# A change to a kernel

A Trainium2 kernel in raw Bass. Each change is traced through the code before it is run; then its result is given, and at the end why.

## The inputs

From the reference program:

~~~python
D_MODEL = 2048
BATCH = 1
SEQ = 256
DEPTH = 1
PLE_DIM = 256
MIX_WIDTH = D_MODEL
HG_KEY = 128
HG_VAL = 128
HG_WIDTH = MIX_WIDTH // 2
HG_HEADS = HG_WIDTH // HG_KEY
ATT_HEAD_DIM = 128
ATT_WIDTH = MIX_WIDTH - HG_WIDTH
ATT_HEADS = ATT_WIDTH // ATT_HEAD_DIM
DILATED_BRANCHES = ((128, 1), (512, 4), (2048, 16))
ATT_BLOCK = 128
CHUNK = 64
D_FF = 5632
CONV_WIDTH = 3
EPS = 1e-6
IN_SIZES = (HG_WIDTH, HG_WIDTH, HG_WIDTH, HG_WIDTH, ATT_WIDTH, ATT_WIDTH, ATT_WIDTH)
IN_COLS = sum(IN_SIZES)
MEM_LEN = 256
HEAD_DIM = 128
N_CONV_GROUPS = 4
CONV_W = N_CONV_GROUPS * HEAD_DIM
CONV_K = 31
N_FOX_HEADS = 8
FOX_W = N_FOX_HEADS * HEAD_DIM
N_MEM_HEADS = 4
MEM_W = N_MEM_HEADS * HEAD_DIM
MIX_W = CONV_W + FOX_W + MEM_W
Q_BLOCK = 128
FORGET_BIAS_INIT = 2.0
D_IN = 3 * CONV_W + 4 * FOX_W + N_FOX_HEADS + 2 * MEM_W
_drawn_inputs = setup_inputs
def setup_inputs(seed=0):
    out = dict(first_inputs(seed))
    for name, value in second_inputs(seed + 1).items():
        if name != "x":
            out[name + "_2"] = value
    return out
def setup_inputs(seed=0):
    import zlib
    import numpy as np
    out = dict(_drawn_inputs(seed))
    spreads = {}
    factors = {'conv_b': 3.489,
     'mem_2': 3.391,
     'norm_g_2': 4.972,
     'mem_norm_g_2': 8.0,
     'b_f_2': 64.0,
     'conv_b_2': 39.043,
     'conv_ln_g_2': 42.152,
     'conv_ln_b_2': 171.871,
     'w_mem_kv_2': 3.228}
    for name, (base, spread) in spreads.items():
        noise = np.random.default_rng([zlib.crc32(name.encode()), seed]).standard_normal(out[name].shape)
        drawn = base * np.exp(spread * noise) if base else spread * noise
        out[name] = __import__('jax').numpy.asarray(drawn.astype(out[name].dtype))
    for name, factor in factors.items():
        out[name] = (out[name] * factor).astype(out[name].dtype)
    return out
~~~

## The kernel

This version passes the check below. Parts that the changes do not touch are left out, as marked.

~~~python
from contextlib import ExitStack
import numpy as np
import concourse.bass as bass
from concourse import mybir
F32 = mybir.dt.float32
F32R = mybir.dt.float32r
BF16 = mybir.dt.bfloat16
U8 = mybir.dt.uint8
ALU = mybir.AluOpType
ACT = mybir.ActivationFunctionType
AX_X = mybir.AxisListType.X
P = 128
T = 256
D = 2048
KT = D // P
HEADS = 8
MEM_HEADS = 4
GROUPS = 4
TAPS = 31
# ... lines 20 to 27 left out
PARTS = 3
FOX_ROWS = 2 * PARTS * HEADS
QUARTERS = 4
# ... lines 31 to 40 left out
G_FOX, U_FOX = 258, 208
# ... lines 42 to 46 left out
V = {}
# ... lines 48 to 53 left out
        V[name] = at
        at += n
    return at
N_VEC = _vector_columns()
class Chain:
    def __init__(self, eng, sem):
        self.eng, self.sem, self.base, self.j = eng, sem, 0, 0
    def link(self, ins):
        self.j += 1
        ins.then_inc(self.sem, 1)
        self.eng.wait_ge(self.sem, self.base + self.j)
    def enter(self, i, per):
        self.start, self.per = self.base + self.j, per
        self.base, self.j = self.start + i * per, 0
    def leave(self, n):
        assert self.j == self.per, f"{self.sem}: {self.j} steps in the loop's body, {self.per} stated"
        self.base, self.j = self.start + n * self.per, 0
def build(nc, a, out):
    with ExitStack() as ctx:
        def sem(name):
            return ctx.enter_context(nc.semaphore(name))
# ... lines 75 to 88 left out
        vec = sb("vec", [P, N_VEC])
        ident = sb("ident", [P, P])
        ones = sb("ones", [P, P])
        bfox = sb("bfox", [FOX_ROWS, 1])
# ... lines 93 to 95 left out
        rstd = sb("rstd", [P, T])
        acc = sb("acc", [P, T])
        cols = sb("cols", [P, 32])
# ... lines 99 to 101 left out
        mult = sb("mult", [P, 3 * P], BF16)
# ... lines 103 to 108 left out
        act_a = sb("act_a", [P, KT, 2 * T], F32R)
# ... lines 110 to 173 left out
        upad = work2("upad", [P, GROUPS, TAPS - 1 + T])
        uc = work2("uc", [P, GROUPS, T])
        usq = work2("usq", [P, GROUPS, T])
# ... lines 177 to 181 left out
        sg_c = work2("sg_c", [P, GROUPS, T])
# ... lines 183 to 185 left out
        fgx = work2("fgx", [P, T])
        fge = work2("fge", [P, T])
        fvtok = work2("fvtok", [P, 2, P])
        fs = work2("fs", [P, 4 * P])
        fpT = work2("fpT", [P, 4 * P])
        fo = work2("fo", [P, T])
        zf = work2("zf", [FOX_ROWS, T])
        z1 = work2("z1", [FOX_ROWS, T])
        z2 = work2("z2", [FOX_ROWS, T])
        one8 = work2("one8", [FOX_ROWS, T])
        fox_rows = work2("fox_rows", [FOX_ROWS, 2 * HEADS + 2 + PARTS])
        cc = work2("cc", [FOX_ROWS, T])
        cpos = work2("cpos", [FOX_ROWS, T // 2])[:, :].bitcast(BF16)
        cneg = work2("cneg", [FOX_ROWS, T // 2])[:, :].bitcast(BF16)
        cpart = [work2(f"cpart{n}", [FOX_ROWS, T // 2])[:, :].bitcast(BF16) for n in range(2)]
# ... lines 201 to 206 left out
        ps_lev = ctx.enter_context(nc.psum_tensor("ps_lev", [P, 2, 2, T], F32))
        ps_sc = ctx.enter_context(nc.psum_tensor("ps_sc", [P, 2 * T], F32))
        ps_t = ctx.enter_context(nc.psum_tensor("ps_t", [P, 2 * T], F32))
# ... lines 210 to 214 left out
        def s(name):
            if name not in S:
                S[name] = sem(name)
            return S[name]
# ... lines 219 to 235 left out
        def step(name, n):
            kind, before = steps[name]
# ... lines 238 to 242 left out
        def wait(eng, name, n):
            if not (isinstance(n, int) and n == 0):
                eng.wait_ge(s(name), n)
        def output_made(eng, g, o, last, before):
            eng.wait_ge(*((w_used, g + 1) if o == last else (part_made, before + o + 1)))
# ... lines 248 to 263 left out
        def column(name, i, n=1):
            return vec[:, bass.ds(V[name] + i, n)]
        @block.sync
        def _(sp):
# ... lines 268 to 279 left out
            def constant(dst, name, done="consts_in"):
                full = tuple(slice(None) for _ in dst.shape)
                sp.dma_start(dst[full], a[name]).then_inc(s(done), 16)
            sp.dma_start(vec[:, 0:KT], a["vec"][:, 0:KT]).then_inc(s("vec_in"), 16)
# ... lines 284 to 290 left out
            sp.dma_start(vec[:, KT:], a["vec"][:, KT:]).then_inc(s("consts_in"), 16)
# ... lines 292 to 303 left out
            for c in range(2 * QUARTERS):
                load(G_OUT + NS + c, a["w_a"][G_OUT + NS + c], (G_OUT + NS + c) % NS)
                dst, src, done = (mem_again, "memT", "mem_back") if c < QUARTERS else (h, "xT", "x_back")
                q = quarter(c % QUARTERS)
                sp.dma_start(dst[:, q, :], a[src][:, q, :]).then_inc(s(done), 16)
# ... lines 309 to 317 left out
            sp.dma_start(fox_rows[:, :], a["fox_rows"]).then_inc(s("fox_in"), 16)
# ... lines 319 to 324 left out
        def _(act):
            chain = Chain(act, scalar_step)
            link = chain.link
            def hi(start, i, per, j, cells=KT):
                slot = (start + j) % NS
                act.wait_ge(w_landed[slot], i * (16 * per // NS) + 16 * ((start + j) // NS + 1))
                act.activation(whi[:, slot, 0:cells * P], stage[:, slot, 0:cells * P], ACT.Copy).then_inc(w_hi, 1)
            def evac(u, b, ahead=0):
                act.wait_ge(w_used, u + ahead + 1)
                act.wait_ge(out_free, u + 1)
                act.activation(small[:, b, :], ps[:, b, T:2 * T], ACT.Copy).then_inc(small_ready, 1)
            def inverse_root(t, waits, done):
                act.wait_ge(*waits)
                link(act.activation(t, t, ACT.Ln))
                act.activation(t, t, ACT.Exp, scale=-0.5).then_inc(done, 1)
            def norm(t, name):
                inverse_root(t, event(name + "_ms"), event(name + "_norm")[0])
            def split_hi(dst, src, done, scale=1.0):
                act.activation(dst, src, ACT.Copy, scale=scale).then_inc(step(done, 0)[0] if done in steps else s(done), 1)
            act.wait_ge(out_free, 2)
            act.activation(dummy[:, 1:2], dummy[:, 0:1], ACT.Copy)
            def hi_quarter(g, c):
                part = cells_of(c)
                act.activation(whi[:, g, part], stage[:, g, part], ACT.Copy).then_inc(first_done("hi", c), 1)
# ... lines 349 to 368 left out
            def attention_turned(n):
                wait(act, "p_turned", n + 1)
                act.activation(pT[:, :], ps_t[:, 0:3 * P], ACT.Copy).then_inc(s("pT_ready"), 1)
            def attention_out(n):
                wait(act, "att_out", n + 1)
                act.activation(xs_mix[:, bass.ds(HEADS + n, 1), 0:T], ps_b.unsqueeze(1), ACT.Copy).then_inc(s("att_hi"), 1)
            def recurrence_out(n):
                wait(act, "o_done", n + 1)
                act.activation(xs_mix[:, bass.ds(n, 1), 0:T], osb[:, :].unsqueeze(1), ACT.Copy).then_inc(s("o_hi"), 1)
            def mixers_head(i, before=None, memory=True):
# ... lines 379 to 385 left out
                act.activation(ef[:, :], hfx[:, :], ACT.Exp, scale=-1.0).then_inc(s("hf_exp"), 1)
# ... lines 387 to 391 left out
                act.activation(eq[:, :], hqx[:, :], ACT.Exp, scale=-1.0).then_inc(s("hq_exp"), 1)
# ... lines 393 to 407 left out
                act.activation(vtok[:, :, :], ps_t[:, 0:T].rearrange("p (a b) -> p a b", a=2), ACT.Copy).then_inc(s("vtok_ready"), 1)
# ... lines 409 to 415 left out
                act.activation(sT[:, P:2 * P], ps_cross, ACT.Copy).then_inc(s("cross_ready"), 1)
                wait(act, "att_max", i + 1)
                act.activation(sm[:, 0:P], sm[:, 0:P], ACT.Exp, bias=cols[:, 2:3]).then_inc(s("att_exp"), 1)
                act.activation(sm[:, P:3 * P], sm[:, P:3 * P], ACT.Exp, bias=cols[:, 3:4]).then_inc(s("att_exp"), 1)
# ... lines 420 to 426 left out
                act.activation(avtok[:, :, :], ps_t[:, 0:T].rearrange("p (a b) -> p a b", a=2), ACT.Copy).then_inc(s("avtok_ready"), 1)
                wait(act, "hg_lin", i + 1)
                act.activation(eg[:, :], hgx[:, :], ACT.Exp, scale=-1.0).then_inc(s("hg_exp"), 1)
# ... lines 430 to 477 left out
            def split_gated(pair):
                act.wait_ge(s("gv_done"), pair + 1)
                act.activation(big[:, bass.ds(pair, 1), 0:T], cy[:, 1:2, :], ACT.Copy).then_inc(s("xs_g_hi"), 1)
            def mlp_pairs(i, first=False, last=False):
                for q in range(2):
                    u = U_UP + 4 * i + 2 * q
                    pair = 2 * i + q
# ... lines 485 to 499 left out
                    act.wait_ge(s("gate_conv"), pair + 1)
# ... lines 501 to 507 left out
            def down_pair(i, last=False):
                for j in range(8):
                    if j % 4 == 3:
                        act.wait_ge(w_used, G_DOWN + 8 * i + j + 1)
                        act.wait_ge(out_free, U_DOWN + 2 * i + j // 4 + 1)
                        act.activation(small[:, j // 4, :], ps[:, j // 4, T:2 * T], ACT.Copy).then_inc(small_ready, 1)
# ... lines 514 to 522 left out
            def keep(outputs):
                for o in outputs:
                    output_made(act, G_PE + o // 8, o % 8, 7, o // 8 * 7)
                    act.activation(pe_out[:, o, :], whole_outputs[o % 4], ACT.Copy).then_inc(s("pe_kept"), 1)
            def split_h2(c):
                act.wait_ge(*step("h2_ready", c) if c else (s("h2_first"), 1))
                act.activation(xs_h[:, quarter(c), 0:T], h[:, quarter(c), :], ACT.Copy).then_inc(s("xs_h_hi"), 1)
            keep(range(3))
            norm(rstd[:, :], "y")
# ... lines 532 to 541 left out
            act.activation(dummy[:, 0:1], rstd[:, 0:1], ACT.Sigmoid)
            def split_h3(k):
                act.wait_ge(s("h3_ready"), k + 1)
                act.activation(act_a[:, bass.ds(k, 1), 0:T], h[:, bass.ds(k, 1), :], ACT.Copy,
                               scale=column("norm_g_2", k)).then_inc(s("xs_n_hi"), 1)
# ... lines 547 to 556 left out
            with act.Fori(0, 3) as n:
# ... lines 558 to 560 left out
            for n in range(GROUPS):
# ... lines 562 to 565 left out
                if n == 0:
                    norm(rstd[:, :], "h3")
                else:
                    hi(G_CONV, 0, 0, 2 * n + 4)
                act.wait_ge(s("cv_lin"), n + 1)
                act.activation(ce[:, :], cx[:, 1, :], ACT.Sigmoid).then_inc(s("cv_sig"), 1)
                if n == 0:
                    hi(G_CONV, 0, 0, 4)
            act.wait_ge(s("z_abs"), 1)
            act.activation(z1[:, :], z1[:, :], ACT.Exp, scale=-1.0).then_inc(s("z_exp"), 1)
            act.wait_ge(s("z_exp"), 1)
            act.activation(z1[:, :], z1[:, :], ACT.Ln, bias=1.0).then_inc(s("z_ln"), 1)
            def fox_turned(n):
                wait(act, "fp_turned", n + 1)
                act.activation(fpT[:, 0:3 * P], ps_t[:, 0:3 * P], ACT.Copy).then_inc(s("fpT_ready"), 1)
# ... lines 581 to 607 stand in the diff
            def memory_turned(n):
                act.wait_ge(s("mp_turned"), n + 1)
                act.activation(fpT[:, :], ps_t[:, :], ACT.Copy).then_inc(s("mpT_ready"), 1)
            def memory_out(n):
                act.wait_ge(s("mo_done"), n + 1)
                act.activation(xs_y[:, GROUPS + HEADS + n, 0:T], fo[:, :], ACT.Copy).then_inc(s("mo_hi"), 1)
            for n in range(MEM_HEADS):
                u = U_MEM + 2 * n
                evac(u, 0, G_PG - U_PG)
                hi(G_MEM, 0, 0, 2 * n + 3)
                memory_turned(n - 1) if n else fox_turned(HEADS - 1)
                if n == 2:
                    norm(mu[:, :], "uc")
                evac(u + 1, 1, G_PG - U_PG)
# ... lines 622 to 624 left out
                for t in range(2):
                    act.activation(fs[:, t * T:t * T + T], ps_sc[:, t * T:t * T + T], ACT.Exp, bias=cols[:, 20 + t:21 + t],
                                   accum_out=cols[:, 22 + t:23 + t]).then_inc(s("mem_exp"), 1)
                act.wait_ge(s("mg_lin"), n + 1)
                act.activation(fge[:, :], fgx[:, :], ACT.Exp, scale=-1.0).then_inc(s("mg_exp"), 1)
                act.wait_ge(s("mv_turned"), n + 1)
                act.activation(fvtok[:, :, :], ps_b.rearrange("p (a b) -> p a b", a=2), ACT.Copy).then_inc(s("mvtok_ready"), 1)
            act.wait_ge(s("cl_ready"), GROUPS)
            act.activation(usq[:, :, :], uc[:, :, :], ACT.Sigmoid).then_inc(s("cl_sig"), 1)
            for k in range(GROUPS):
                evac(U_CG + k, k % 2, G_CG - U_CG)
                hi(G_CG, 0, 0, k + 3)
                if k == 0:
                    memory_turned(MEM_HEADS - 1)
                    act.wait_ge(s("cs_ready"), 1)
                    act.activation(xs_cv[:, :, 0:T], uc[:, :, :], ACT.Copy).then_inc(s("xs_cv_hi"), 1)
# ... lines 641 to 643 left out
                act.activation(usq[:, k, :], sg_c[:, k, :], ACT.Sigmoid).then_inc(s("cg_sig"), 1)
            for k in range(GROUPS):
                act.wait_ge(s("yc_ready"), k + 1)
                split_hi(xs_y[:, k, 0:T], usq[:, k, :], "xs_yc_hi")
            hi(G_PW, 0, 0, 3)
            with act.Fori(0, 3) as i:
# ... lines 650 to 660 left out
        def _(dve):
            chain = Chain(dve, vector_step)
            link = chain.link
            def lo(start, i, per, j, cells=KT):
                dve.wait_ge(w_hi, i * per + (start + j + 1))
                slot = (start + j) % NS
                part = slice(0, cells * P)
                dve.tensor_tensor(wlo[:, slot, part], stage[:, slot, part], whi[:, slot, part].bitcast(F32),
                                  ALU.subtract).then_inc(w_lo, 1)
            def add(u, b, dst=None):
                dve.wait_ge(small_ready, u + 1)
                dve.tensor_tensor(tmp[:, b, :] if dst is None else dst, ps[:, b, 0:T], small[:, b, :],
                                  ALU.add).then_inc(out_free, 1)
            def scaled(u, b, dst, done, by=None, factor=None):
                dve.wait_ge(out_free, u + 3)
                by = rstd[:, :] if by is None else by
                if factor is None:
                    dve.tensor_tensor(dst, tmp[:, b, :], by, ALU.mult).then_inc(s(done), 1)
                else:
                    dve.scalar_tensor_tensor(out=dst, in0=tmp[:, b, :], scalar=factor, in1=by,
                                             op0=ALU.mult, op1=ALU.mult).then_inc(s(done), 1)
            def logistic(e, exp_done, n):
                dve.wait_ge(s(exp_done), n)
                link(dve.tensor_scalar(e, e, LARGE, 1.0, ALU.min, ALU.add))
                link(dve.reciprocal(e, e))
# ... lines 686 to 688 left out
            def lo_quarter(g, c):
                part = cells_of(c)
                dve.wait_ge(*first_count("hi", g, c))
                dve.tensor_tensor(wlo[:, g, part], stage[:, g, part], whi[:, g, part].bitcast(F32),
                                  ALU.subtract).then_inc(first_done("lo", c), 1)
# ... lines 694 to 719 left out
            def mem_lo(half):
                for k in range(half * KT // 2, (half + 1) * KT // 2):
                    dve.wait_ge(*step("xs_mem_hi", k + 1))
                    dve.scalar_tensor_tensor(out=xs_mem[:, k, T:2 * T], in0=mem_raw[:, k, :],
                                             scalar=column("mem_norm_g_2", k), in1=xs_mem[:, k, 0:T].bitcast(F32),
                                             op0=ALU.mult, op1=ALU.subtract).then_inc(s("xs_mem"), 1)
# ... lines 726 to 731 left out
            def attention_split(n):
                wait(dve, "att_hi", n + 1)
                dve.tensor_tensor(xs_mix[:, bass.ds(HEADS + n, 1), T:2 * T], ps_b.unsqueeze(1),
                                  xs_mix[:, bass.ds(HEADS + n, 1), 0:T].bitcast(F32), ALU.subtract).then_inc(s("att_split"), 1)
# ... lines 736 to 738 left out
            def recurrence_split(n):
                wait(dve, "o_hi", n + 1)
                dve.tensor_tensor(xs_mix[:, bass.ds(n, 1), T:2 * T], osb[:, :].unsqueeze(1),
                                  xs_mix[:, bass.ds(n, 1), 0:T].bitcast(F32), ALU.subtract).then_inc(s("mix_done"), 1)
            diag = sT[:, :].rearrange("p (c t) -> p c t", c=3)[:, 0:3:2, :]
            def place_levels(i, levels):
                for n in levels:
# ... lines 746 to 749 left out
                    mask, made = lmask[:, n, :].rearrange("p (c t) -> p c t", c=2), ps_lev[:, n // 2 % 2, n % 2, :]
                    if n == 0:
                        dst, made = diag, made.rearrange("p (c t) -> p c t", c=2)
                    else:
                        m = 2 ** (n - 1)
                        dst, mask = odd(diag, m), odd(mask, m)
                        made = made[:, 0:P].rearrange("p (c b m) -> p c b m", c=2, m=m)
                    dve.copy_predicated(dst, mask, made).then_inc(s("lev_used"), 1)
            def mixers_head(i, before=None, memory=True):
# ... lines 759 to 815 left out
                dve.tensor_scalar(cols[:, 2:4], cols[:, 0:2], -1.0, None, ALU.mult).then_inc(s("att_max"), 1)
# ... lines 817 to 828 left out
                dve.tensor_scalar(sm[:, 0:P], sm[:, 0:P], cols[:, 6:7], None, ALU.mult).then_inc(s("p_ready"), 1)
                dve.tensor_scalar(sm[:, P:3 * P], sm[:, P:3 * P], cols[:, 7:8], None, ALU.mult).then_inc(s("p_ready"), 1)
# ... lines 831 to 862 left out
            def add_first(t, scaled, done):
                dve.wait_ge(*step(scaled, 1))
# ... lines 865 to 894 left out
            def gate(pair):
                conv(2 * pair + 1, 1, "val_conv")
                dve.wait_ge(s("gelu_done"), pair + 1)
                dve.wait_ge(s("val_conv"), pair + 1)
                dve.tensor_tensor(cy[:, 1, :], cy[:, 1, :], gl[:, :], ALU.mult).then_inc(s("gv_done"), 1)
            def split_gated(pair):
                dve.wait_ge(s("xs_g_hi"), pair + 1)
                dve.tensor_tensor(big[:, bass.ds(pair, 1), T:2 * T], cy[:, 1:2, :],
                                  big[:, bass.ds(pair, 1), 0:T].bitcast(F32), ALU.subtract).then_inc(s("xs_g"), 1)
            def mlp_pairs(i, first=False, last=False):
                for q in range(2):
                    u = U_UP + 4 * i + 2 * q
                    pair = 2 * i + q
# ... lines 908 to 940 left out
            for k in range(2):
                dve.wait_ge(s("xs_p_hi"), k + 1)
                dve.tensor_tensor(xs_p[:, k, T:2 * T], p_raw[:, k, :], xs_p[:, k, 0:T].bitcast(F32),
                                  ALU.subtract).then_inc(s("xs_p"), 1)
            down_pair(KT // 2 - 1, last=True)
            def split_h2(c):
                dve.wait_ge(s("xs_h_hi"), c + 1)
                dve.tensor_tensor(xs_h[:, quarter(c), T:2 * T], h[:, quarter(c), :],
                                  xs_h[:, quarter(c), 0:T].bitcast(F32), ALU.subtract).then_inc(s("xs_h"), 1)
# ... lines 950 to 966 left out
            def gated(k, b):
                dve.wait_ge(s("pg_sig"), k + 1)
                link(dve.tensor_tensor(pg_s[:, b:b + 1, :], pg_s[:, b:b + 1, :], pe_out[:, bass.ds(k, 1), :], ALU.mult))
                dve.tensor_tensor(h[:, bass.ds(k, 1), :], h[:, bass.ds(k, 1), :], pg_s[:, b:b + 1, :], ALU.add)\
                   .then_inc(s("h3_ready"), 1)
            def split_h3(k):
                dve.wait_ge(s("xs_n_hi"), k + 1)
                dve.scalar_tensor_tensor(out=act_a[:, bass.ds(k, 1), T:2 * T], in0=h[:, bass.ds(k, 1), :],
                                         scalar=column("norm_g_2", k), in1=act_a[:, bass.ds(k, 1), 0:T].bitcast(F32),
                                         op0=ALU.mult, op1=ALU.subtract).then_inc(s("xs_n"), 1)
            def gate_blocks(i, first=False):
                for j in range(4):
                    k = 4 * i + j
                    add(U_PG + k, j % 2, dst=pg_x[:, j % 2, :])
# ... lines 981 to 986 left out
            with dve.Fori(0, 3) as n:
                chain.enter(n, 4)
                gate_blocks(n + 1)
                chain.leave(3)
            gated(KT - 1, 1)
            split_h3(KT - 1)
            link(dve.memset(upad[:, :, :], 0.0))
            link(dve.memset(one8[:, :], 1.0))
            for n in range(GROUPS):
                u = U_CONV + 2 * n
                add(u, 0)
                if n == 0:
                    dve.wait_ge(*event("h3_summed"))
                    mean_square(ps_b, rstd[:, :], "h3_ms")
                    lo(G_CONV, 0, 0, 3)
                    add(u + 1, 1)
                    dve.wait_ge(s("fox_in"), 3 * 16)
                    dve.tensor_tensor(wfg[:, :, :], wfg[:, :, :],
                                      column("norm_g_2", 0, KT).unsqueeze(2).to_broadcast([P, KT, FOX_ROWS]), ALU.mult).then_inc(s("wfg_ready"), 1)
                    dve.wait_ge(*event("h3_norm"))
                    scaled(u, 0, cx[:, 0, :], "ca_lin")
                    scaled(u + 1, 1, cx[:, 1, :], "cv_lin")
                    lo(G_CONV, 0, 0, 4)
                else:
                    lo(G_CONV, 0, 0, 2 * n + 3)
                    scaled(u, 0, cx[:, 0, :], "ca_lin")
                    add(u + 1, 1)
                    lo(G_CONV, 0, 0, 2 * n + 4)
                    scaled(u + 1, 1, cx[:, 1, :], "cv_lin")
# ... lines 1016 to 1038 stand in the diff
            def fox_split(n):
                wait(dve, "fo_hi", n + 1)
                dve.tensor_tensor(xs_y[:, bass.ds(GROUPS + n, 1), T:2 * T], fo[:, :].unsqueeze(1),
                                  xs_y[:, bass.ds(GROUPS + n, 1), 0:T].bitcast(F32), ALU.subtract).then_inc(s("fo_split"), 1)
            def fox_head(i, before=None):
                u = U_FOX + 4 * i
                add(u, 0)
# ... lines 1046 to 1051 stand in the diff
                add(u + 1, 1)
                lo(G_FOX, i, 4, 4)
                scaled(u + 1, 1, fkT[:, :], "fk2_ready")
                add(u + 2, 0)
                lo(G_FOX, i, 4, 5)
# ... lines 1057 to 1079 stand in the diff
                fox_head(n + 1, n)
                chain.leave(HEADS - 1)
            uc_mean = ps_lev[:, 0, 0, :]
            uc_square = ps_lev[:, 1, 0, :]
            by_mean = mu[:, :].unsqueeze(1).to_broadcast([P, GROUPS, T])
            def memory_gated(n):
                dve.wait_ge(s("mo_ready"), n + 1)
                dve.tensor_tensor(fo[:, :], ps_a, fge[:, :], ALU.mult).then_inc(s("mo_done"), 1)
            def memory_split(n):
                dve.wait_ge(s("mo_hi"), n + 1)
                dve.tensor_tensor(xs_y[:, GROUPS + HEADS + n, T:2 * T], fo[:, :],
                                  xs_y[:, GROUPS + HEADS + n, 0:T].bitcast(F32), ALU.subtract).then_inc(s("mo_split"), 1)
            for n in range(MEM_HEADS):
                u = U_MEM + 2 * n
                if n == 2:
                    dve.wait_ge(*event("usq_summed"))
                    dve.tensor_scalar(mu[:, :], uc_square, 1.0 / (GROUPS * P), EPS, ALU.mult, ALU.add).then_inc(event("uc_ms")[0], 1)
                add(u, 0)
                scaled(u, 0, fqT[:, :], "mq_ready", factor=SCALE)
                lo(G_MEM, 0, 0, 2 * n + 3)
                if n == 3:
                    dve.wait_ge(*event("uc_norm"))
                    link(dve.tensor_tensor(uc[:, :, :], uc[:, :, :], by_mean, ALU.mult))
                    for k in range(GROUPS):
                        dve.tensor_scalar(uc[:, k, :], uc[:, k, :], column("conv_ln_g", k), column("conv_ln_b", k),
# ... lines 1105 to 1108 left out
                link(dve.tensor_reduce(cols[:, 18:20], ps_sc[:, :].rearrange("p (c t) -> p c t", c=2), AX_X, ALU.max))
                dve.tensor_scalar(cols[:, 20:22], cols[:, 18:20], -1.0, None, ALU.mult).then_inc(s("mem_max"), 1)
                scaled(u + 1, 1, fgx[:, :], "mg_lin")
                lo(G_MEM, 0, 0, 2 * n + 4)
                memory_split(n - 1) if n else fox_split(HEADS - 1)
                dve.wait_ge(s("mem_exp"), 2 * n + 2)
                link(dve.reciprocal(cols[:, 24:26], cols[:, 22:24]))
                for t in range(2):
                    dve.tensor_scalar(fs[:, t * T:t * T + T], fs[:, t * T:t * T + T], cols[:, 24 + t:25 + t], None,
                                      ALU.mult).then_inc(s("mp_ready"), 1)
                logistic(fge[:, :], "mg_exp", n + 1)
                link(dve.tensor_tensor(fge[:, :], fge[:, :], fgx[:, :], ALU.mult))
                if n == 0:
                    dve.wait_ge(*event("uc_summed"))
                    link(dve.tensor_scalar(mu[:, :], uc_mean, 1.0 / (GROUPS * P), None, ALU.mult))
                    link(dve.tensor_tensor(uc[:, :, :], uc[:, :, :], by_mean, ALU.subtract))
                    dve.tensor_tensor(usq[:, :, :], uc[:, :, :], uc[:, :, :], ALU.mult).then_inc(s("usq_ready"), 1)
            dve.wait_ge(s("cl_sig"), 1)
            dve.tensor_tensor(uc[:, :, :], uc[:, :, :], usq[:, :, :], ALU.mult).then_inc(s("cs_ready"), 1)
            for k in range(GROUPS):
                add(U_CG + k, k % 2)
                scaled(U_CG + k, k % 2, sg_c[:, k, :], "cg_lin")
                lo(G_CG, 0, 0, k + 3)
                if k == 1:
                    memory_gated(MEM_HEADS - 1)
                    dve.wait_ge(s("xs_cv_hi"), 1)
                    dve.tensor_tensor(xs_cv[:, :, T:2 * T], uc[:, :, :], xs_cv[:, :, 0:T].bitcast(F32),
                                      ALU.subtract).then_inc(s("xs_cv"), 1)
# ... lines 1137 to 1140 left out
            for k in range(GROUPS + 1):
                if k < GROUPS:
                    output_made(dve, G_PW, k, GROUPS - 1, 14)
                    dve.tensor_tensor(usq[:, k, :], whole_outputs[k], sg_c[:, k, :], ALU.mult).then_inc(s("yc_ready"), 1)
                if k:
                    dve.wait_ge(s("xs_yc_hi"), k)
                    dve.tensor_tensor(xs_y[:, k - 1, T:2 * T], usq[:, k - 1, :], xs_y[:, k - 1, 0:T].bitcast(F32),
                                      ALU.subtract).then_inc(s("xs_yc"), 1)
# ... lines 1149 to 1170 left out
        def _(pool):
            chain = Chain(pool, pool_step)
            link = chain.link
            def halve(t, n, dst, done):
# ... lines 1175 to 1177 left out
                pool.tensor_tensor(dst, t[:, 0, :], t[:, 1, :], ALU.add).then_inc(event(done)[0], 1)
# ... lines 1179 to 1209 left out
            def squares_and_gain(count, tile, sq, ready, done, gain):
                link(pool.memset(acc[:, :], 0.0))
                total = acc[:, :].unsqueeze(1)
                with pool.Fori(0, count) as i:
                    chain.enter(i, 1)
# ... lines 1215 to 1217 left out
                    if gain is not None:
                        g = column(gain, i).unsqueeze(2).to_broadcast([P, 1, T])
                        pool.tensor_tensor(tile(i), tile(i), g, ALU.mult).then_inc(step(done + "_gain", 0)[0], 1)
                    pool.wait_ge(*step(done + "_acc", i + 1))
                    chain.leave(count)
# ... lines 1223 to 1225 left out
            squares_and_gain(KT, lambda i: mixed[:, bass.ds(i, 1), :], sq1[:, :].unsqueeze(1),
                             lambda i: pool.wait_ge(out_free, U_OUT + i + 3), "mixed", "ln_mix_post")
            def residual(t, name):
                by_norm = rstd[:, :].unsqueeze(1).to_broadcast([P, KT // QUARTERS, T])
# ... lines 1230 to 1245 left out
            def token_norm(i):
                for q in range(4):
                    n = 4 * i + q
                    pool.wait_ge(out_free, U_UP + n + 3)
                    wait(pool, "gate_conv" if q % 2 == 0 else "val_conv", 2 * i + q // 2)
                    pool.tensor_tensor(upb[:, q % 2, 2:T + 2], tmp[:, q % 2, :], rstd[:, :], ALU.mult).then_inc(s("up_ready"), 1)
            token_norm(0)
            pool.wait_ge(*event("mem_norm"))
            pool.tensor_tensor(mkv[:, :, :], mkv[:, :, :], rstd_mem[:, :].unsqueeze(1).to_broadcast([P, HEADS, T]),
                               ALU.mult).then_inc(s("mkv_ready"), 1)
            with pool.Fori(0, FT // 2 - 1) as n:
                token_norm(n + 1)
            squares_and_gain(KT, lambda i: y[:, bass.ds(i, 1), :], sq2[:, :].unsqueeze(1),
                             lambda i: pool.wait_ge(out_free, U_DOWN + i + 3), "y", "ln_ffn_post")
            pool.wait_ge(*event("y_norm"))
# ... lines 1261 to 1285 stand in the diff
            link(pool.tensor_tensor(usq[:, 0:2, :], usq[:, 0:2, :], usq[:, 2:4, :], ALU.add))
            pool.tensor_tensor(usq[:, 0, :], usq[:, 0, :], usq[:, 1, :], ALU.add).then_inc(event("usq_sum")[0], 1)
            pool.wait_ge(*event("h3_ms"))
            squares_and_gain(KT - 1, lambda i: h4[:, bass.ds(i, 1), :], sq4[:, 0:1, :],
                             lambda i: pool.wait_ge(s("h4_ready"), i + 1), "h4", "final_g")
            pool.wait_ge(s("h4_last_sq"), 1)
            link(pool.tensor_tensor(h4[:, KT - 1, :], h4[:, KT - 1, :],
                                    column("final_g", KT - 1).to_broadcast([P, T]), ALU.mult))
            pool.wait_ge(*step("h4_gain", KT - 1))
            pool.wait_ge(*event("h4_norm"))
            by_norm = rstd[:, :].unsqueeze(1).to_broadcast([P, KT // QUARTERS, T])
            last = quarter(QUARTERS - 1)
            pool.tensor_tensor(o_out[:, last, :], h4[:, last, :], by_norm, ALU.mult).then_inc(s("o_last"), 1)
        @block.tensor
        def _(pe):
# ... lines 1301 to 1304 left out
            def cells(slot, bank, xs, order, opens=True, closes=True, ready=None):
                for n, c in enumerate(order):
                    if ready is not None:
# ... lines 1308 to 1313 left out
            def whole(start, i, per, j, u, bank, xs, order=tuple(range(KT)), ready=None):
                await_block(start, i, per, j, u)
                cells((start + j) % NS, bank, xs, order, ready=ready).then_inc(w_used, 1)
            def column_sums(dst, srcs, waits, done):
                for n, src in enumerate(srcs):
                    pe.wait_ge(*waits(n))
                    ins = pe.matmul(dst, ones[:, :], src, start=n == 0, stop=n == len(srcs) - 1)
                ins.then_inc(event(done)[0], 1)
            def turn(dst, src, done, inc=1):
                ins = pe.transpose(dst, src, ident[:, :])
                if inc:
                    ins.then_inc(s(done), 1)
            def masked_scores(q, k, terms):
                for t, (c0, c1) in enumerate(((0, P), (P, 3 * P))):
                    rows, n = slice(t * P, t * P + P), c1 - c0
                    for m, (l, r) in enumerate(terms(rows, n)):
# ... lines 1330 to 1332 left out
            def weighted(dst, v, pt):
                pe.matmul(dst, v[:, 0, :], pt[:, 0:T], start=True, stop=False)
                return pe.matmul(dst[:, P:T], v[:, 1, :], pt[:, T:3 * P], start=False, stop=True)
# ... lines 1336 to 1365 left out
            def mixers_head(i, before=None, memory=True):
# ... lines 1367 to 1369 left out
                def first_whole(g, u, b):
# ... lines 1371 to 1376 left out
                    cells(g, b, act_a, range(KT), ready=ready).then_inc(w_used, 1)
# ... lines 1378 to 1385 left out
                else:
# ... lines 1387 to 1390 left out
                    cells(2, b, act_a, range(KT // 2, KT), opens=False).then_inc(w_used, 1)
# ... lines 1392 to 1410 left out
                if first:
# ... lines 1412 to 1414 left out
                    cells((start + 6) % NS, b, act_a, range(3 * KT // 4, KT), opens=False).then_inc(w_used, 1)
# ... lines 1416 to 1433 left out
            half = len(early) // 2
# ... lines 1435 to 1458 left out
            for j in range(2):
                whole(G_UP, 0, 0, j, U_UP + j, j % 2, act_a, ready=None if j else lambda c: pe.wait_ge(s("xs_u"), c + 1))
# ... lines 1461 to 1463 left out
            cells((G_UP + 2) % NS, 0, act_a, range(KT // 2, KT), opens=False).then_inc(w_used, 1)
# ... lines 1465 to 1480 left out
            def parts(g, outs, last, per, xs, kept=None):
                pe.wait_ge(w_lo, g + 1)
                for o in outs:
                    if kept is not None and kept + o >= len(whole_outputs):
                        pe.wait_ge(s("pe_kept"), kept + o - len(whole_outputs) + 1)
                    place = whole_outputs[o % len(whole_outputs)]
                    for c in range(per):
                        cell = slice((o * per + c) * P, (o * per + c + 1) * P)
# ... lines 1489 to 1498 left out
            for j in range(4):
                whole(G_PG, 0, 0, j, U_PG + j, j % 2, xs_h,
                      ready=None if j else lambda c: pe.wait_ge(s("xs_h"), c * QUARTERS // KT + 1))
            with pe.Fori(0, 3) as i:
                for j in range(4):
                    whole(G_PG + 4, i, 4, j, U_PG + 4 + 4 * i + j, j % 2, xs_h)
            late = KT - 2
            for j in range(2):
                await_block(G_CONV, 0, 0, j, U_CONV + j)
                cells((G_CONV + j) % NS, j, act_a, range(late), closes=False,
                      ready=None if j else lambda c: pe.wait_ge(s("xs_n"), c + 1))
            for j in range(2):
                cells((G_CONV + j) % NS, j, act_a, range(late, KT), opens=False,
                      ready=None if j else lambda c: pe.wait_ge(s("xs_n"), c + 1)).then_inc(w_used, 1)
            column_sums(ps_b, [acc[:, :]], lambda n: step("h3_acc", KT), "h3_summed")
            for j in range(2, 2 * GROUPS):
                whole(G_CONV, 0, 0, j, U_CONV + j, j % 2, act_a)
            pe.wait_ge(s("wfg_ready"), 1)
            for k in range(KT):
                ins = pe.matmul(ps_t[0:FOX_ROWS, 0:T], wfg[:, k, :], h[:, k, :], start=k == 0, stop=k == KT - 1)
            ins.then_inc(s("fl_ready"), 1)
            def fox_turned(n):
                wait(pe, "fp_ready", 2 * n + 2)
                for c in range(3):
                    turn(ps_t[:, c * P:(c + 1) * P], fs[:, c * P:(c + 1) * P], "fp_turned", c == 2)
            def fox_out(n):
                wait(pe, "fvtok_ready", n + 1)
                wait(pe, "fpT_ready", n + 1)
                weighted(ps_a, fvtok, fpT).then_inc(s("fo_ready"), 1)
# ... lines 1528 to 1546 stand in the diff
            fox_head(0)
            with pe.Fori(0, HEADS - 1) as n:
                fox_head(n + 1, n)
            def memory_turned(n):
                pe.wait_ge(s("mp_ready"), 2 * n + 2)
                for t in range(2):
                    for m in range(2):
                        turn(ps_t[:, m * T + t * P:m * T + t * P + P], fs[:, t * T + m * P:t * T + m * P + P],
                             "mp_turned", t and m)
            def memory_out(n):
                pe.wait_ge(s("mvtok_ready"), n + 1)
                pe.wait_ge(s("mpT_ready"), n + 1)
                wait(pe, "mo_done", n)
                pe.matmul(ps_a, fvtok[:, 0, :], fpT[:, 0:T], start=True, stop=False)
                pe.matmul(ps_a, fvtok[:, 1, :], fpT[:, T:2 * T], start=False, stop=True).then_inc(s("mo_ready"), 1)
            column_sums(ps_lev[:, 0, 0, :], [sg_c[:, 2, :]], lambda n: event("uc_sum"), "uc_summed")
            pe.wait_ge(s("mkv_ready"), 1)
            for n in range(MEM_HEADS):
                u = U_MEM + 2 * n
                whole(G_MEM, 0, 0, 2 * n, u, 0, act_a)
                memory_turned(n - 1) if n else fox_turned(HEADS - 1)
                whole(G_MEM, 0, 0, 2 * n + 1, u + 1, 1, act_a)
# ... lines 1569 to 1575 left out
                if n == 1:
                    column_sums(ps_lev[:, 1, 0, :], [usq[:, 0, :]], lambda n: event("usq_sum"), "usq_summed")
            for k in range(GROUPS):
                whole(G_CG, 0, 0, k, U_CG + k, k % 2, act_a)
# ... lines 1580 to 1584 left out
            parts(G_PW, range(GROUPS), GROUPS - 1, GROUPS, xs_cv)
            pe.wait_ge(s("fo_split"), HEADS)
            pe.wait_ge(s("mo_split"), MEM_HEADS)
            order = tuple(range(GROUPS, KT)) + tuple(range(GROUPS))
            with pe.Fori(0, 4) as i:
                for j in range(4):
                    whole(G_OUT2, i, 4, j, U_OUT2 + 4 * i + j, j % 2, xs_y, order,
                          ready=None if j else lambda c: c == 0 and pe.wait_ge(s("xs_yc"), GROUPS))
            column_sums(ps_a, [acc[:, :], sq4[:, 1, :]],
                        lambda n: (s("h4_last_sq"), 1) if n else step("h4_acc", KT - 1), "h4_summed")
def kernel(**inputs):
# ... lines 1596 to 1626 left out
    bfox = np.tile(get["b_f_2"].reshape(HEADS), 2 * PARTS).reshape(FOX_ROWS, 1)
    fox_rows = np.zeros((2, PARTS, HEADS, 2 * HEADS + 2 + PARTS), f32)
# ... lines 1629 to 1632 left out
    fox_rows = fox_rows.reshape(FOX_ROWS, -1)
    cw = np.stack([vector(x) for x in (*get["conv_w"][0], get["conv_b"][0])], axis=2)
    cw = np.stack([cw[:, :FT], cw[:, FT:]], axis=2).reshape(P, 8 * FT)
    taps = np.stack([vector(x) for x in get["conv_w_2"][0]], axis=2).reshape(P, GROUPS * TAPS)
    vec = np.concatenate([
# ... lines 1638 to 1669 left out
~~~

## The check

Each version is built for the chip and then run in the instruction-level simulator with its race detector on. The run must end, and the outputs must be finite and agree with the reference within bounds. A version can fail by a data race, a semaphore race, a deadlock, NaN or inf, wrong values, a read of memory that it has not written, or a refusal by the build. The simulator fills memory that was never written with NaN and refuses most reads of bytes that still belong to an earlier tile. The race detector takes semaphore waits and drains, with what follows from them, as order. Queue order serves between TensorE's matmuls and transposes, except in the row-tile case below; on another engine it does not order a compute instruction's write after an earlier compute instruction's read, whatever the distance. It also counts as data races, when nothing orders them, two engines on one PSUM bank and 32-partition quadrant, reads included; two matmuls from different row tiles of one tiling mode into one bank and quadrant; and two Pool instructions in which different Q7 cores both read or both write the same 16 partitions, the cores being counted from each operand's start partition. A wait on an engine's compute instruction covers its earlier compute instructions. Most reads of SBUF or PSUM bytes last written under another tensor's name are refused, padding included.

## Change 1, to the kernel above

~~~diff
--- before.py
+++ after.py
@@ -581,27 +581,53 @@
             def fox_out(n):
                 wait(act, "fo_done", n + 1)
                 act.activation(xs_y[:, bass.ds(GROUPS + n, 1), 0:T], fo[:, :].unsqueeze(1), ACT.Copy).then_inc(s("fo_hi"), 1)
+            def tap_column(tap, k):
+                return vec[:, bass.ds(V["taps"] + k * TAPS + tap, 1)]
+            def first_taps():
+                act.wait_ge(s("u_ready"), GROUPS)
+                for k in range(GROUPS):
+                    act.activation(uc[:, k, :], upad[:, k, 0:T], ACT.Identity, scale=tap_column(0, k),
+                                   bias=column("conv_b_2", k)).then_inc(s("product_made"), 1)
+            def tap_products(i, j):
+                made = (sg_c, usq)[j % 2]
+                if not (isinstance(i, int) and j <= 2):
+                    act.wait_ge(s("product_added"), i * 8 + 2 * (j - 2))
+                for k in range(GROUPS):
+                    act.activation(made[:, k:k + 1, :], upad[:, k:k + 1, bass.ds(4 * i + j, T)], ACT.Copy,
+                                   scale=tap_column(4 * i + j, k)).then_inc(s("product_made"), 1)
             def fox_head(i, before=None):
                 u = U_FOX + 4 * i
                 evac(u, 0, G_PG - U_PG)
                 hi(G_FOX, i, 4, 3)
-                if before is not None:
-                    fox_turned(before)
+                if before is None:
+                    first_taps()
+                else:
+                    tap_products(before, 3)
                 evac(u + 1, 1, G_PG - U_PG)
                 hi(G_FOX, i, 4, 4)
+                if before is None:
+                    tap_products(0, 1)
+                else:
+                    fox_turned(before)
+                    tap_products(before, 4)
                 evac(u + 2, 0, G_PG - U_PG)
                 hi(G_FOX, i, 4, 5)
-                if before is not None:
+                if before is None:
+                    tap_products(0, 2)
+                else:
                     fox_out(before)
-                wait(act, "fox_max", i + 1)
-                act.activation(fs[:, 0:P], fs[:, 0:P], ACT.Exp, bias=cols[:, 10:11], accum_out=cols[:, 12:13]).then_inc(s("fox_exp"), 1)
-                act.activation(fs[:, P:3 * P], fs[:, P:3 * P], ACT.Exp, bias=cols[:, 11:12], accum_out=cols[:, 13:14]).then_inc(s("fox_exp"), 1)
+                    tap_products(before, 5)
                 evac(u + 3, 1, G_PG - U_PG)
                 hi(G_FOX, i, 4, 6)
                 wait(act, "fg_lin", i + 1)
                 act.activation(fge[:, :], fgx[:, :], ACT.Exp, scale=-1.0).then_inc(s("fg_exp"), 1)
                 wait(act, "fv_turned", i + 1)
                 act.activation(fvtok[:, :, :], ps_b.rearrange("p (a b) -> p a b", a=2), ACT.Copy).then_inc(s("fvtok_ready"), 1)
+                wait(act, "fox_max", i + 1)
+                act.activation(fs[:, 0:P], fs[:, 0:P], ACT.Exp, bias=cols[:, 10:11], accum_out=cols[:, 12:13]).then_inc(s("fox_exp"), 1)
+                act.activation(fs[:, P:3 * P], fs[:, P:3 * P], ACT.Exp, bias=cols[:, 11:12], accum_out=cols[:, 13:14]).then_inc(s("fox_exp"), 1)
+                if before is not None:
+                    tap_products(before, 6)
             fox_head(0)
             with act.Fori(0, HEADS - 1) as n:
                 fox_head(n + 1, n)
@@ -1016,23 +1042,24 @@
                 dve.wait_ge(s("cv_sig"), n + 1)
                 dve.wait_ge(s("ca_lin"), n + 1)
                 dve.tensor_tensor(upad[:, n, TAPS - 1:], cx[:, 0, :], ce[:, :], ALU.mult).then_inc(s("u_ready"), 1)
-            dve.wait_ge(s("fl_ready"), 1)
-            link(dve.tensor_tensor(zf[:, :], ps_t[0:FOX_ROWS, 0:T], rstd[0:FOX_ROWS, :], ALU.mult))
-            link(dve.tensor_scalar(zf[:, :], zf[:, :], bfox[:, 0:1], None, ALU.add))
-            link(dve.tensor_scalar(z1[:, :], zf[:, :], -1.0, None, ALU.mult))
-            dve.tensor_tensor(z1[:, :], zf[:, :], z1[:, :], ALU.max).then_inc(s("z_abs"), 1)
-            link(dve.tensor_scalar(zf[:, :], zf[:, :], 0.0, None, ALU.min))
-            dve.wait_ge(s("z_ln"), 1)
-            link(dve.tensor_tensor(z2[:, :], zf[:, :], z1[:, :], ALU.subtract))
-            link(dve.tensor_tensor_scan(cc[:, :], one8[:, :], z2[:, :], 0.0, ALU.mult, ALU.add))
-            for n, (whole_c, left) in enumerate(((cc, z1), (z1, z2))):
-                link(dve.tensor_copy(cpart[n], whole_c[:, :]))
-                link(dve.tensor_tensor(left[:, :], whole_c[:, :], cpart[n], ALU.subtract))
-            keeps = [fox_rows[:, 2 * HEADS + 2 + n:2 * HEADS + 3 + n] for n in range(PARTS)]
-            link(dve.tensor_scalar(cc[:, :], z2[:, :], keeps[2], None, ALU.mult))
-            for n in range(2):
-                link(dve.scalar_tensor_tensor(out=cc[:, :], in0=cpart[n], scalar=keeps[n], in1=cc[:, :],
-                                              op0=ALU.mult, op1=ALU.add))
+            def forget_gate():
+                dve.wait_ge(s("fl_ready"), 1)
+                link(dve.tensor_tensor(zf[:, :], ps_t[0:FOX_ROWS, 0:T], rstd[0:FOX_ROWS, :], ALU.mult))
+                link(dve.tensor_scalar(zf[:, :], zf[:, :], bfox[:, 0:1], None, ALU.add))
+                link(dve.tensor_scalar(z1[:, :], zf[:, :], -1.0, None, ALU.mult))
+                dve.tensor_tensor(z1[:, :], zf[:, :], z1[:, :], ALU.max).then_inc(s("z_abs"), 1)
+                link(dve.tensor_scalar(zf[:, :], zf[:, :], 0.0, None, ALU.min))
+                dve.wait_ge(s("z_ln"), 1)
+                link(dve.tensor_tensor(z2[:, :], zf[:, :], z1[:, :], ALU.subtract))
+                link(dve.tensor_tensor_scan(cc[:, :], one8[:, :], z2[:, :], 0.0, ALU.mult, ALU.add))
+                for n, (whole_c, left) in enumerate(((cc, z1), (z1, z2))):
+                    link(dve.tensor_copy(cpart[n], whole_c[:, :]))
+                    link(dve.tensor_tensor(left[:, :], whole_c[:, :], cpart[n], ALU.subtract))
+                keeps = [fox_rows[:, 2 * HEADS + 2 + n:2 * HEADS + 3 + n] for n in range(PARTS)]
+                link(dve.tensor_scalar(cc[:, :], z2[:, :], keeps[2], None, ALU.mult))
+                for n in range(2):
+                    link(dve.scalar_tensor_tensor(out=cc[:, :], in0=cpart[n], scalar=keeps[n], in1=cc[:, :],
+                                                  op0=ALU.mult, op1=ALU.add))
             def fox_gated(n):
                 wait(dve, "fo_ready", n + 1)
                 dve.tensor_tensor(fo[:, :], ps_a, fge[:, :], ALU.mult).then_inc(s("fo_done"), 1)
@@ -1046,6 +1073,8 @@
                 lo(G_FOX, i, 4, 3)
                 wait(dve, "fsc_ready", i)
                 scaled(u, 0, fqT[:, :], "fq_ready", factor=SCALE)
+                if before is None:
+                    forget_gate()
                 for n, t in enumerate((cpos, cneg)):
                     dve.tensor_scalar(t, cc[:, :], fox_rows[:, bass.ds(i + n * HEADS, 1)],
                                       fox_rows[:, 2 * HEADS + n:2 * HEADS + n + 1], ALU.mult, ALU.add).then_inc(s("c_ready"), 1)
@@ -1057,23 +1086,23 @@
                 scaled(u + 2, 0, fvT[:, :], "fv_ready")
                 if before is not None:
                     fox_gated(before)
+                add(u + 3, 1)
+                lo(G_FOX, i, 4, 6)
+                if before is not None:
+                    fox_split(before)
+                scaled(u + 3, 1, fgx[:, :], "fg_lin")
                 wait(dve, "fsc_ready", i + 1)
                 wait(dve, "fp_turned", i)
                 link(dve.tensor_tensor(fs[:, 0:3 * P], ps_sc[:, 0:3 * P], bias_fox, ALU.add))
                 link(dve.tensor_reduce(cols[:, 8:9], fs[:, 0:P], AX_X, ALU.max))
                 link(dve.tensor_reduce(cols[:, 9:10], fs[:, P:3 * P], AX_X, ALU.max))
                 dve.tensor_scalar(cols[:, 10:12], cols[:, 8:10], -1.0, None, ALU.mult).then_inc(s("fox_max"), 1)
-                if before is not None:
-                    fox_split(before)
-                add(u + 3, 1)
+                logistic(fge[:, :], "fg_exp", i + 1)
+                link(dve.tensor_tensor(fge[:, :], fge[:, :], fgx[:, :], ALU.mult))
                 wait(dve, "fox_exp", 2 * i + 2)
                 link(dve.reciprocal(cols[:, 14:16], cols[:, 12:14]))
                 dve.tensor_scalar(fs[:, 0:P], fs[:, 0:P], cols[:, 14:15], None, ALU.mult).then_inc(s("fp_ready"), 1)
                 dve.tensor_scalar(fs[:, P:3 * P], fs[:, P:3 * P], cols[:, 15:16], None, ALU.mult).then_inc(s("fp_ready"), 1)
-                lo(G_FOX, i, 4, 6)
-                scaled(u + 3, 1, fgx[:, :], "fg_lin")
-                logistic(fge[:, :], "fg_exp", i + 1)
-                link(dve.tensor_tensor(fge[:, :], fge[:, :], fgx[:, :], ALU.mult))
             fox_head(0)
             with dve.Fori(0, HEADS - 1) as n:
                 chain.enter(n, 7)
@@ -1261,25 +1290,20 @@
             residual(y, "y")
             squares_and_gain(KT, lambda i: h[:, bass.ds(i, 1), :], sq3.unsqueeze(1),
                              lambda i: pool.wait_ge(s("h3_ready"), i + 1), "h3", None)
-            pool.wait_ge(s("u_ready"), GROUPS)
-            taps = vec[:, V["taps"]:V["taps"] + GROUPS * TAPS].rearrange("p (k t) -> p k t", k=GROUPS)
-            every = [P, GROUPS, T]
-            def tap_product(dst, tap):
-                return pool.tensor_tensor(dst, upad[:, :, bass.ds(tap, T)],
-                                          taps[:, :, bass.ds(tap, 1)].to_broadcast(every), ALU.mult)
-            tap_product(uc[:, :, :], 0).then_inc(s("tap_done"), 1)
-            pool.wait_ge(s("tap_done"), 1)
-            pool.tensor_tensor(uc[:, :, :], uc[:, :, :], column("conv_b_2", 0, GROUPS).unsqueeze(2).to_broadcast(every),
-                               ALU.add).then_inc(s("tap_done"), 1)
-            with pool.Fori(0, (TAPS - 1) // 2) as i:
-                chain.enter(i, 2)
-                for j, made in enumerate((usq, sg_c)):
-                    pool.wait_ge(s("tap_done"), 2 * i + j + 1)
-                    link(tap_product(made[:, :, :], 2 * i + j + 1))
-                    pool.wait_ge(s("tap_done"), 2 * i + j + 2)
-                    pool.tensor_tensor(uc[:, :, :], uc[:, :, :], made[:, :, :], ALU.add).then_inc(s("tap_done"), 1)
-                chain.leave((TAPS - 1) // 2)
-            pool.wait_ge(s("tap_done"), TAPS + 1)
+            def add_tap(i, j):
+                made = (sg_c, usq)[j % 2]
+                for half in range(2):
+                    pair = slice(2 * half, 2 * half + 2)
+                    pool.wait_ge(s("product_made"), i * 16 + 4 * j + 2 * half + 2)
+                    if not (isinstance(i, int) and j == 1):
+                        pool.wait_ge(s("product_added"), i * 8 + 2 * (j - 1) + half - 1)
+                    pool.tensor_tensor(uc[:, pair, :], uc[:, pair, :], made[:, pair, :], ALU.add).then_inc(s("product_added"), 1)
+            add_tap(0, 1)
+            add_tap(0, 2)
+            with pool.Fori(0, HEADS - 1) as n:
+                for j in range(3, 7):
+                    add_tap(n, j)
+            pool.wait_ge(s("product_added"), 2 * (TAPS - 1))
             link(pool.tensor_tensor(sg_c[:, 0:2, :], uc[:, 0:2, :], uc[:, 2:4, :], ALU.add))
             pool.tensor_tensor(sg_c[:, 2, :], sg_c[:, 0, :], sg_c[:, 1, :], ALU.add).then_inc(event("uc_sum")[0], 1)
             pool.wait_ge(s("usq_ready"), 1)
@@ -1528,19 +1552,19 @@
             def fox_head(i, before=None):
                 u = U_FOX + 4 * i
                 whole(G_FOX, i, 4, 0, u, 0, act_a)
+                whole(G_FOX, i, 4, 1, u + 1, 1, act_a)
                 if before is not None:
                     fox_turned(before)
-                whole(G_FOX, i, 4, 1, u + 1, 1, act_a)
+                whole(G_FOX, i, 4, 2, u + 2, 0, act_a)
                 if before is not None:
                     fox_out(before)
-                whole(G_FOX, i, 4, 2, u + 2, 0, act_a)
+                whole(G_FOX, i, 4, 3, u + 3, 1, act_a)
                 wait(pe, "c_ready", 2 * i + 2)
                 wait(pe, "fq_ready", i + 1)
                 wait(pe, "fk2_ready", i + 1)
                 wait(pe, "fox_max", i)
                 masked_scores(fqT, fkT, lambda rows, n: ((cpos[:, rows], cneg[:, 0:n]),))\
                     .then_inc(s("fsc_ready"), 1)
-                whole(G_FOX, i, 4, 3, u + 3, 1, act_a)
                 wait(pe, "fv_ready", i + 1)
                 turn(ps_b[:, 0:P], fvT[:, 0:P], None, 0)
                 turn(ps_b[:, P:T], fvT[:, P:T], "fv_turned")
~~~

### Trace

1. Hunks in diff order.
   - ACT: adds `tap_column`, `first_taps` and `tap_products` (reads `upad`, `vec`; writes `uc`, `usq`, `sg_c`; semaphores `product_made`, `product_added`). `fox_head` is reordered, with `fox_turned` and the two `fs` Exps moved.
   - DVE, first: the forget-gate block becomes `forget_gate()` (`zf`, `z1`, `z2`, `cc`, `cpart`, `ps_t`; `fl_ready`, `z_abs`, `z_ln`).
   - DVE, second: `fox_head` calls it when `before is None`, after `scaled(u, 0, fqT...)`.
   - DVE, third: `add(u + 3, 1)`, `lo(..., 6)`, `fox_split`, `scaled` to `fgx` and `logistic` move relative to the softmax.
   - Pool: `tap_product` and `tap_done` go. `add_tap` adds two halves of `made` into `uc`.
   - PE: the `whole` calls move ahead of `fox_turned`, `fox_out` and the scores.

2. Tap coverage. `first_taps` handles tap 0 with bias. `tap_products(0, 1)` and `(0, 2)` handle taps 1 and 2. Loop trips n = 0..6 call j = 3..6, so 4n+j gives 3..6 on the first trip, 15..18 at n = 3 and 27..30 on the last. All 31 taps occur once. Tap 30 reads `upad` columns 30..285, and the width is 30 + 256 = 286, so the read stays in bounds.

3. `product_made` counts. `first_taps` gives 4 and each tap gives 4, so after tap t, halves 0 and 1 are complete at 4t+2 and 4t+4. Pool waits for `i * 16 + 4 * j + 2 * half + 2`: tap 1 gives 6 and 8, tap 17 (i = 3, j = 5) gives 70 and 72, tap 30 (i = 6, j = 6) gives 122 and 124. The total is 4 + 120 = 124. These agree.

4. Can ACT overwrite a product that Pool still reads? Odd taps use `usq` and even taps `sg_c`, and the alternation holds across the trip boundary from j = 6 to j = 3. Before tap t, ACT waits for `i * 8 + 2 * (j - 2)` = 2(t-2), which is both halves of tap t-2. Tap 3 needs 2, tap 30 needs 56. Taps 1 and 2 are first uses. The overwrite is held off.

5. Do successive Pool additions to one half of `uc` race? Half 0 of tap t waits for 2(t-1)-1, the increment of half 0 of tap t-1. Half 1 waits for 2(t-1), that of half 1. For tap 2 these are 1 and 2; for tap 30 they are 57 and 58. The one addition allowed in flight is on the other pair of groups. The final wait, `2 * (TAPS - 1)` = 60, equals 30 taps × 2.

6. Operand legality of the new ACT work. `vec` columns as a `[P,1]` scale on `ACT.Copy` occur in `split_h3` too, and the Trainium skill (ScalarE: Activation LUTs) gives scale and bias as immediates or per-partition operands. All operands are fp32 in SBUF. The DVE writes of `upad` are covered by `u_ready >= GROUPS`. Since the `u_ready` chain passes `h3_norm` and `cv_sig`, it also follows earlier Pool and ACT work on those bytes.

7. Moved forget gate. It exchanges semaphores with ACT: DVE increments `z_abs`, ACT answers `z_ln`. The ACT side is not in the diff. It stands after the conv loop and before `fox_head(0)`: `act.wait_ge(s("z_abs"), 1)`, Exp of `z1`, wait for `z_exp`, Ln with `z_ln`. Hunk 1 starts at line 581 in both files, so nothing above it moved.

8. Does DVE reach `z_abs` without anything that ACT issues later? DVE now finishes the conv loop and enters `fox_head(0)` with i = 0, u = U_FOX = 208. Its first call is `add(u, 0)`, which starts with `dve.wait_ge(small_ready, u + 1)`, that is `small_ready >= 209`.

9. Who brings `small_ready` to 209? `evac` increments it once per unit, and `add(u)` pairs with `evac(u)` through u + 1. The last conv unit is 207, being one below U_FOX, so its `add` needs 208. The next increment is `evac(u, 0, G_PG - U_PG)` with u = 208, the first line of ACT's `fox_head(0)`. That lies after `act.wait_ge(s("z_abs"), 1)` on the same engine. Part of the ACT conv loop is left out, but `evac(208)` is printed in `fox_head(0)`. An additional earlier increment would shift the count by which every `add` is tied to its `evac`.

10. The resulting state: ACT waits for `z_abs >= 1`. The only increment of `z_abs` is in `forget_gate()`, which DVE reaches only after `add(208, 0)`. DVE waits for `small_ready >= 209`, issued by ACT only after `z_abs`. Neither wait can be met.

11. Is there a way round through another engine? PE can finish G_FOX unit 0 and raise `w_used`, and it can raise `fl_ready` as before, but neither feeds `z_abs` or `small_ready`. Pool passes neither value. Further, `lo(G_FOX, i, 4, 3)`, also ahead of `forget_gate()`, needs `w_hi >= 258 + 3 + 1 = 262`. The ACT call `hi(G_FOX, 0, 4, 3)` that supplies this is behind the same `z_abs` wait. This is a second cycle over the same pair.

12. The old order, for contrast: DVE ran the whole gate straight after the conv loop, before `add(208, 0)`. Its only ACT need was `z_ln`, which ACT gave before entering `fox_head(0)`. Moving one side alone reversed that.

13. Remaining reorderings, briefly. On ACT, `fvtok` for head i is written after `fox_out(before)` has waited for `fo_done`, which follows PE's `weighted` read of the old `fvtok`. The `fs` Exps wait for `fox_max`. DVE's new `fs` write keeps `wait(dve, "fp_turned", i)`. On DVE, `fgx` and `fge` are used after `fox_gated(before)`, as the head order requires. In head 0, PE's scores wait for `c_ready`, which is never reached because of step 10.

14. Forecast. The tap arithmetic and its semaphores hold. The riskiest part is the displaced gate. Its cycle is fixed by program order on ACT and DVE and is met on every schedule, before any fox head completes. The run should stop with ACT at `z_abs` and DVE at `small_ready`. No certain earlier fault appears in the printed lines.

Verdict before the run: it deadlocks (chance of passing: 3 in 100).

### Result

The version deadlocked.

~~~text
DeadlockException: Deadlock detected!
simulate(): machine quiescent with 53 timeline(s) still parked — deadlock:
  core 0 I-1522: parked on SemWait { wait: SyncWait { sync_type: semaphore, id: 174, ant_name: Some("z_abs"), wait_mode: sem_ge_imm, wait_value: Some(1), wait_reg: None }, receive_overhead_ns: 8 }
  core 0 I-3492: parked on SemWait { wait: SyncWait { sync_type: semaphore, id: 108, ant_name: Some("small_ready"), wait_mode: sem_ge_imm, wait_value: Some(209), wait_reg: None }, receive_overhead_ns: 7 }
  core 0 I-4422: parked on SemWait { wait: SyncWait { sync_type: semaphore, id: 178, ant_name: Some("product_made"), wait_mode: sem_ge_imm, wait_value: Some(6), wait_reg: None }, receive_overhead_ns: 35 }
[cut]
~~~

## Trying a fix

Steps 8 to 10 found it: I-1522 is ACT at `z_abs` 1, and I-3492 is DVE at `small_ready` 209 in `add(208, 0)`. ACT's half of the exchange must follow `evac(208)` and `hi(G_FOX, 0, 4, 3)` yet precede `evac(209)`; moving it keeps the displaced gate.

~~~diff
--- before.py
+++ after.py
@@ -572,8 +572,9 @@
                 if n == 0:
                     hi(G_CONV, 0, 0, 4)
-            act.wait_ge(s("z_abs"), 1)
-            act.activation(z1[:, :], z1[:, :], ACT.Exp, scale=-1.0).then_inc(s("z_exp"), 1)
-            act.wait_ge(s("z_exp"), 1)
-            act.activation(z1[:, :], z1[:, :], ACT.Ln, bias=1.0).then_inc(s("z_ln"), 1)
+            def forget_gate():
+                act.wait_ge(s("z_abs"), 1)
+                act.activation(z1[:, :], z1[:, :], ACT.Exp, scale=-1.0).then_inc(s("z_exp"), 1)
+                act.wait_ge(s("z_exp"), 1)
+                act.activation(z1[:, :], z1[:, :], ACT.Ln, bias=1.0).then_inc(s("z_ln"), 1)
             def fox_turned(n):
                 wait(act, "fp_turned", n + 1)
@@ -602,4 +603,5 @@
                 if before is None:
                     first_taps()
+                    forget_gate()
                 else:
                     tap_products(before, 3)
~~~

ACT now issues `evac(208)` and `hi(G_FOX, 0, 4, 3)` before it waits for `z_abs`, so DVE can pass `add`, `lo` and `scaled` and enter its gate. `first_taps` needs only `u_ready`, which the conv loop gives. `z_ln` comes before `evac(209)`, and DVE asks for that one only after its gate. No count changes. The remaining risk is a fault in the tap products or the head's new order that the deadlock hid. Chance of passing: 80 in 100.

The patched version passed the check.

The pass confirms that the cycle is gone and shows no second fault; the patched version was not run on a chip. The patch cures the fault and keeps the late gate. One claim is too strict: ACT's half must "precede `evac(209)`". That call needs `w_used` 260 and `out_free` 210, the latter from `add(207)`; by the printed waits the limit is `evac(211)`, which needs `add(209)`; the waits of `await_block` and of the loads are left out. Given up: `z_ln` waits behind `first_taps()`, and `evac(209)` behind `z_abs`.

## Why change 1 failed

Two in-order streams must not each wait for an increment that the other issues later. The rule comes from the code and the message. The Trainium skill (The Big Picture) gives each engine its own instruction stream, synchronised through semaphores, and its hang guide names unsatisfiable waits as a cause. Before the change, both halves of the exchange stood ahead of `fox_head(0)`, which protected them. A chip should hang too; not run.

The trace in hindsight. The forecast was right, and the cause too. Steps 8 to 10 decided it and hold. Recounted: `product_made` 124, `product_added` 60, `w_hi` 262.

Step 9 rested partly on left-out lines of the ACT conv loop; the parked wait for 209 settles that doubt. The second cycle of step 11, through `w_hi`, lies behind the first and was not reached. The patched version does not have it, since ACT now issues `hi(G_FOX, 0, 4, 3)` before it waits for `z_abs`. The pass also leaves the tap handshakes and reorderings of steps 2 to 6 and 13 without a fault under this check.

To carry over. When a block that exchanges semaphores with another engine is moved later in one stream, check each increment inside it: no wait it now stands behind may need, directly or through another engine, something that the partner issues only after its own wait for that increment.
